# A change to a kernel

A Trainium2 kernel in Tile. Each change is traced through the code before it is run; then its result is given, and at the end why.

## The inputs

From the reference program:

~~~python
D_MODEL = 1024
BATCH = 1
SEQ = 1024
DEPTH = 2
GRID_W = 64
CTX_LEN = 256
NORM_EPS = 1e-6
NA_HEADS = 4
NA_HEAD_DIM = 64
NA_ROWS = 8
NA_COLS = 16
NA_QCOLS = 16
NA_KCOLS = NA_QCOLS + NA_COLS
NA_WIDTH = NA_HEADS * NA_HEAD_DIM
DF_HEADS = 4
DF_HEAD_DIM = 32
DF_WIDTH = DF_HEADS * 2 * DF_HEAD_DIM
DF_Q_BLOCK = 128
ROPE_BASE = 10000.0
SSM_HEADS = 8
SSM_HEAD_DIM = 64
SSM_D_INNER = SSM_HEADS * SSM_HEAD_DIM
SSM_GROUPS = 2
SSM_STATE = 128
SSM_CONV = 5
SSM_CHUNK = 128
SSM_CONV_DIM = SSM_D_INNER + 2 * SSM_GROUPS * SSM_STATE
D_MIX = NA_WIDTH + DF_WIDTH + SSM_D_INNER
IN_SPLITS = (NA_WIDTH, NA_WIDTH, NA_WIDTH, DF_WIDTH, DF_WIDTH, DF_WIDTH, SSM_D_INNER, SSM_CONV_DIM, 2 * SSM_HEADS)
IN_COLS = sum(IN_SPLITS)
D_FF = 2816
FFN_CONV = 3
kernel_name = 'hymba_style_na_diff_ssd_block'
~~~

The reference program's inputs, by name, type and shape:

~~~text
x: float32 [1, 1024, 1024]
c: float32 [1, 1024]
ctx: float32 [1, 256, 1024]
c_ctx: float32 [1024]
w_ada: float32 [2, 1024, 6144]
b_ada: float32 [2, 6144]
g_mix: float32 [2, 1024]
g_ffn: float32 [2, 1024]
w_in: float32 [2, 1024, 3088]
na_q_gain: float32 [2, 64]
na_k_gain: float32 [2, 64]
na_rpb: float32 [2, 4, 15, 31]
df_q_gain: float32 [2, 32]
df_k_gain: float32 [2, 32]
df_lambda: float32 [2, 4, 32]
df_subln: float32 [2, 64]
ssm_conv_w: float32 [2, 5, 1024]
ssm_conv_b: float32 [2, 1024]
ssm_dt_bias: float32 [2, 2, 8]
ssm_a_log: float32 [2, 2, 8]
ssm_d: float32 [2, 8]
ssm_norm: float32 [2, 512]
w_out: float32 [2, 1024, 1024]
ffn_w_up: float32 [2, 1024, 5632]
ffn_conv_w: float32 [2, 3, 2816]
ffn_conv_b: float32 [2, 2816]
ffn_w_down: float32 [2, 2816, 1024]
~~~

## The kernel

This version passes the check below. Parts that the changes do not touch are left out, as marked.

~~~python
from contextlib import ExitStack, contextmanager
import math
import numpy as np
import concourse.bass as bass
import concourse.tile as tile
from concourse import mybir
from concourse._compat import with_exitstack
F32 = mybir.dt.float32
F32R = mybir.dt.float32r
ACTF = mybir.ActivationFunctionType
ALU = mybir.AluOpType
AX = mybir.AxisListType
PSUM = bass.MemoryType.PSUM
DRAM = bass.MemoryType.DRAM
D = 1024
KT = 8
SEQ = 1024
CTX = 256
T = SEQ + CTX
NL = 2
GRID_W = 64
EPS = 1e-6
NF = 22
# ... lines 24 to 29 stand in the diff
V_CW = 0
V_CB = V_CW + 40
V_FW = V_CB + 8
V_FB = V_FW + 66
V_NAQ = V_FB + 22
V_NAK = V_NAQ + 1
V_DFQ = V_NAK + 1
V_DFK = V_DFQ + 1
V_SUB = V_DFK + 1
# ... lines 39 to 65 left out
def hybrid_kernel(ctx, tc, xin, cc, w_ada, bada, gmf, w_in, w_dt, w_out, w_up, w_dn, vec, cst, rope, nab, out):
    nc = tc.nc
    V, S, G, PE, SP = nc.vector, nc.scalar, nc.gpsimd, nc.tensor, nc.sync
    const = ctx.enter_context(tc.tile_pool(name="const", bufs=1))
# ... lines 70 to 91 left out
    w_p = ctx.enter_context(tc.tile_pool(name="w", bufs=3))
    mm_p = ctx.enter_context(tc.tile_pool(name="mm", bufs=3, space=PSUM))
    ps_p = ctx.enter_context(tc.tile_pool(name="ps", bufs=1, space=PSUM))
    dr = ctx.enter_context(tc.tile_pool(name="dr", bufs=1, space=DRAM))
    @contextmanager
    def prio(off):
        p0 = tc.cur_priority
        tc.cur_priority = p0 + off
        yield
        tc.cur_priority -= off
    def at_prio(gen, off):
        while True:
            with prio(off):
                if next(gen, "end") == "end":
                    return
            yield
    def phase(name, side="left"):
        return tc.tile_pool(name=name, bufs=1, side=side, reuse_waits="tile")
    bg = [iter(())]
    bg_rate = [1.0]
    bg_due = [0.0]
    def bg_step():
        bg_due[0] += bg_rate[0]
        while bg_due[0] >= 1.0:
            bg_due[0] -= 1.0
            next(bg[0], None)
    def bg_finish():
        for _ in bg[0]:
            pass
    cs = const.tile([128, NCST], F32, name="cs")
    SP.dma_start(out=cs, in_=cst)
    vc = const.tile([128, NL, NV], F32, name="vc")
    SP.dma_start(out=vc, in_=vec)
    ccs = const.tile([128, KT, 2], F32, name="ccs")
    SP.dma_start(out=ccs, in_=cc)
    bad = const.tile([128, NL, 48], F32, name="bad")
    SP.dma_start(out=bad, in_=bada)
    gm = const.tile([128, NL, 2, KT], F32, name="gm")
    SP.dma_start(out=gm, in_=gmf)
# ... lines 131 to 137 left out
    sil = ccs
    act(out=sil, in_=ccs, func=ACTF.Silu)
    sil4 = const.tile([128, KT, 4], F32R, name="sil4")
    V.tensor_copy(out=sil4[:, :, 0:2], in_=sil)
    V.tensor_tensor(out=sil4[:, :, 2:4], in0=sil, in1=sil4[:, :, 0:2].bitcast(F32), op=ALU.subtract)
    mods = [const.tile([128, 6, KT, 2], F32, name=f"mods{l}") for l in range(NL)]
    amod = [const.tile([128, 2, KT, 2], F32, name=f"amod{l}") for l in range(NL)]
    ALLC = [(0, 512), (512, 512), (1024, 256)]
    MAINC = ALLC[:2]
    hH = [[None] * 3 for _ in range(KT)]
    hL = [[None] * 3 for _ in range(KT)]
    hp = [None, None]
    def open_h(nm):
        hp[0] = ExitStack()
        hp[1] = hp[0].enter_context(tc.tile_pool(name=nm, bufs=1, side="right", reuse_waits="tile"))
    def close_h():
        hp[0].close()
    def new_h(ci=None):
        h_p = hp[1]
        for i, (_, n) in enumerate(ALLC):
            if ci is None or ci == i:
                for k in range(KT):
                    hH[k][i] = h_p.tile([128, n], F32R, tag=f"hH{k}_{i}", name=f"hH{k}_{i}")
                    hL[k][i] = h_p.tile([128, n], F32R, tag=f"hL{k}_{i}", name=f"hL{k}_{i}")
    def hsl(hx, k, t0, n):
        ci = t0 // 512
        o = t0 - ALLC[ci][0]
        return hx[k][ci][:, o:o + n]
    def load_raw(src, pool=None):
        w = (pool or w_p).tile([128, 1024], F32, tag="wr", name="wr", bufs=6 if pool else 2)
        SP.dma_start(out=w, in_=src)
        return w
    def load_w(src, eng=None):
        wr = load_raw(src)
# ... lines 172 to 176 left out
    def mmt(n=512):
        return mm_p.tile([128, 512], F32, tag="mm", name="mm")
    def pst(tag, bufs):
        return ps_p.tile([128, 512], F32, tag=tag, name=tag, bufs=bufs)
    def split(out_h, out_l, src, eng=None):
        S.copy(out=out_h, in_=src)
        (eng or V).tensor_tensor(out=out_l, in0=src, in1=out_h.bitcast(F32), op=ALU.subtract)
    def ada_half(l, s, e, split_w, pool=None):
        pa = pst("o", 1)
        nr = 4 if split_w else 2
        for j in range(4):
            src = w_ada[l, j * 256:(j + 1) * 256, s * 1024 + e * 512:s * 1024 + (e + 1) * 512] \
                .rearrange("(k p) c -> p k c", k=2)
            if split_w:
                ws = load_w(src, V)
            else:
                ws = (load_raw(src, pool),)
            for i, w in enumerate(ws):
                for kk in range(2):
                    k = 2 * j + kk
                    st = sil4[:, k] if split_w else sil[:, k]
                    PE.matmul(pa[0:nr, :], st, w[:, kk * 512:(kk + 1) * 512],
# ... lines 199 to 220 stand in the diff
            for e in range(2):
# ... lines 222 to 241 stand in the diff
        for _ in range(n):
            next(side[0], None)
    def side_finish():
        for _ in side[0]:
            pass
    def norm_temps(pool):
        tl = lambda nm, n=512: pool.tile([128, n], F32, name=nm)
        return dict(acc=[tl(f"acc{i}", n) for i, (_, n) in enumerate(ALLC)], sq=[tl("sq0"), tl("sq1")],
                    rv=tl("rv"), nt=[tl(f"nt{i}") for i in range(4)])
    def norm_sq(tmp, ci, k, xv):
        n = ALLC[ci][1]
        acc = tmp["acc"][ci][:, :n]
        if k == 0:
            act(out=acc, in_=xv, func=ACTF.Square)
        else:
            sq = tmp["sq"][k % 2][:, :n]
            act(out=sq, in_=xv, func=ACTF.Square)
            V.tensor_tensor(out=acc, in0=acc, in1=sq, op=ALU.add)
    def norm_apply(tmp, l, i, xt, ci):
        c0, n = ALLC[ci]
        w = 1 if c0 >= SEQ else 0
        acc = tmp["acc"][ci][:, :n]
        pm = pst("t", 2)
        PE.matmul(pm[:, :n], C(C_ONE), acc, start=True, stop=True)
        rs = acc
        rstd(rs, pm[:, :n], 1.0 / D, tmp["rv"][:, :n], tmp["sq"][0][:, :n])
        new_h(ci)
        for k in range(KT):
            t = tmp["nt"][k % len(tmp["nt"])][:, :n]
            V.tensor_tensor(out=t, in0=xt[k][:, c0:c0 + n], in1=rs, op=ALU.mult)
            act(out=t, in_=t, func=ACTF.Identity,
                scale=amod[l][:, i, k, w:w + 1], bias=mods[l][:, 3 * i, k, w:w + 1])
            oh, ol = hH[k][ci], hL[k][ci]
            V.tensor_copy(out=oh, in_=t)
            (G if k % 2 else V).tensor_tensor(out=ol, in0=t, in1=oh.bitcast(F32), op=ALU.subtract)
    def rstd(out, ps, scale, v, t=None):
# ... lines 278 to 286 left out
        V.scalar_tensor_tensor(out=out, in0=v, scalar=1.5, in1=out, op0=ALU.add, op1=ALU.mult)
    def proj_chunk(wh, wl, c0, n, evac):
        ps = mmt()
        for k in range(KT):
            ks = slice(k * 128, (k + 1) * 128)
            r = hsl(hH, k, c0, n)
            PE.matmul(ps[:, :n], wh[:, ks], r, start=(k == 0), stop=False)
            PE.matmul(ps[:, :n], wh[:, ks], hsl(hL, k, c0, n), start=False, stop=False)
            PE.matmul(ps[:, :n], wl[:, ks], r, start=False, stop=(k == KT - 1))
        evac(ps[:, :n], c0, n)
        bg_step()
    def proj(src, chunks, evac):
        wh, wl = load_w(src)
        for c0, n in chunks:
            proj_chunk(wh, wl, c0, n, evac)
    def proj_many(srcs, chunks, evacs):
        ws = [load_w(x) for x in srcs]
        for c0, n in chunks:
            for (wh, wl), ev in zip(ws, evacs):
                proj_chunk(wh, wl, c0, n, ev)
    def proj_tm(src2, tiles, evac):
        w2 = [load_w(s) for s in src2]
        for t in tiles:
            ps = mmt()
            for k in range(KT):
                wh, wl = w2[k // 4]
                ks = slice((k % 4) * 256, (k % 4 + 1) * 256)
                th, tl = hsl(hH, k, t * 128, 128), hsl(hL, k, t * 128, 128)
                PE.matmul(ps[:, :256], th, wh[:, ks], start=(k == 0), stop=False)
                PE.matmul(ps[:, :256], th, wl[:, ks], start=False, stop=False)
                PE.matmul(ps[:, :256], tl, wh[:, ks], start=False, stop=(k == KT - 1))
            evac(ps[:, :256], t)
            bg_step()
    ud = [dr.tile([8, 128, T], F32, name=f"ud{l}") for l in range(NL)]
    zd = [dr.tile([4, 128, T], F32, name=f"zd{l}") for l in range(NL)]
    qkd = [dr.tile([2, 2, 2, 128, T], F32, name=f"qkd{l}") for l in range(NL)]
    nqd = [dr.tile([2, 2, 2, 128, T], F32, name=f"nqd{l}") for l in range(NL)]
    nvd = [dr.tile([T, 256], F32, name=f"nvd{l}") for l in range(NL)]
    ydd = [dr.tile([8, 2, 128, T], F32, name=f"ydd{l}") for l in range(NL)]
    xtd = [dr.tile([10, 128, 512], F32, name=f"xtd{l}") for l in range(NL)]
    std = [dr.tile([10, 128, 512], F32, name=f"std{l}") for l in range(NL)]
    pvd = [dr.tile([2, 10, 128, 512], F32, name=f"pvd{l}") for l in range(NL)]
    xd = dr.tile([KT, 128, SEQ], F32, name="xd")
    def dfproj(l, dfv, qchunks, lam, gq, gnq, sub, lam_init):
        NT = 10
        with phase(f"dp_{l}", "right") as p:
# ... lines 333 to 339 left out
            V.tensor_reduce(out=ls, in_=lp, axis=AX.X, op=ALU.add)
# ... lines 341 to 343 left out
            V.tensor_scalar(out=lam, in0=lam, scalar1=lam_init, scalar2=None, op0=ALU.add)
# ... lines 345 to 347 left out
            def dfqk(iq, b):
                gain = gq if iq == 0 else vcol(l, V_DFK)
                def ev(ps, c0, n):
                    tl = lambda nm, bufs=2, dt=F32: p.tile([128, 512], dt, tag=nm, name=nm, bufs=bufs)[:, :n]
                    oh, ol = tl("qoh", 2, F32R), tl("qol", 2, F32R)
                    qs, sq, rs, qn = tl("qs"), ol.bitcast(F32), tl("qrs"), tl("qn")
                    act(out=sq, in_=ps, func=ACTF.Square)
                    pm = pst("t", 2)[:, :n]
                    PE.matmul(pm, C(C_BD32), sq, start=True, stop=True)
                    rstd(rs, pm, 1.0 / 32, oh.bitcast(F32), sq)
                    V.scalar_tensor_tensor(out=qn, in0=ps, scalar=gain, in1=rs, op0=ALU.mult, op1=ALU.mult)
                    if c0 < SEQ:
                        pr = pst("t", 2)[:, :n]
                        PE.matmul(pr, C(C_ROPE), qn, start=True, stop=True)
                        G.tensor_tensor(out=qn, in0=qn, in1=rp[:, 0, c0:c0 + n], op=ALU.mult)
                        V.tensor_tensor(out=qs, in0=pr, in1=rp[:, 1, c0:c0 + n], op=ALU.mult)
                        V.tensor_tensor(out=qn, in0=qn, in1=qs, op=ALU.add)
                    split(oh, ol, qn)
                    SP.dma_start(out=qkd[l][iq, b, 0, :, c0:c0 + n], in_=oh.bitcast(F32))
                    SP.dma_start(out=qkd[l][iq, b, 1, :, c0:c0 + n], in_=ol.bitcast(F32))
# ... lines 368 to 374 left out
    def mixer(l):
        full = l == 0
        qchunks = ALLC if full else MAINC
        NT = 10
        ph = ExitStack()
        keep = ph.enter_context(phase(f"keep{l}"))
        dts = keep.tile([128, NT, 16], F32, name="dts")
        la = keep.tile([128, NT, 16], F32, name="la")
        ecs = keep.tile([128, NT, 16], F32, name="ecs")
# ... lines 384 to 388 left out
        with phase(f"m1_{l}") as p:
            pads = []
            for i in range(2):
# ... lines 392 to 394 left out
                pads.append(pd)
            def xbc_ev(b):
                pd = pads[b % 2]
                def ev(ps, c0, n):
                    o = 2 + c0 if c0 < SEQ else 1030
                    S.copy(out=pd[:, o:o + n], in_=ps)
                return ev
            def xbc_conv(b):
# ... lines 403 to 405 left out
                V.tensor_scalar(out=a, in0=pd[:, 0:1284], scalar1=vcol(l, cw), scalar2=vcol(l, V_CB + b),
                                op0=ALU.mult, op1=ALU.add)
                for j in range(1, 5):
                    V.scalar_tensor_tensor(out=a, in0=pd[:, j:j + 1284], scalar=vcol(l, cw + j), in1=a,
                                           op0=ALU.mult, op1=ALU.add)
                act(out=a, in_=a, func=ACTF.Silu)
                SP.dma_start(out=ud[l][b, :, 0:SEQ], in_=a[:, 0:SEQ])
                SP.dma_start(out=ud[l][b, :, SEQ:T], in_=a[:, 1028:1284])
            MARK(nc, f'xbc{l}')
            proj_many([w_in[l, B_XBC + b] for b in range(2)], ALLC, [xbc_ev(b) for b in range(2)])
# ... lines 416 to 420 left out
            for b in range(2, 8):
                proj(w_in[l, B_XBC + b], ALLC, xbc_ev(b))
# ... lines 423 to 425 left out
        da = ExitStack()
        dfv = da.enter_context(phase(f"dfv{l}")).tile([128, NT, 256], F32, name="dfv")
        with phase(f"sw{l}") as sp:
          dte = sp.tile([128, NT, 16], F32, name="dte")
          tot = sp.tile([128, NT, 16], F32, name="tot")
          with phase(f"dtp{l}") as p:
            MARK(nc, f'dt{l}')
            wdr = p.tile([128, KT, 16], F32, name="wdr")
            SP.dma_start(out=wdr, in_=w_dt[l].rearrange("p (k c) -> p k c", k=KT))
            wdt = p.tile([128, KT, 32], F32R, name="wdt")
            V.tensor_copy(out=wdt[:, :, 0:16], in_=wdr)
            V.tensor_tensor(out=wdt[:, :, 16:32], in0=wdr, in1=wdt[:, :, 0:16].bitcast(F32), op=ALU.subtract)
            dt32 = p.tile([32, T], F32, name="dt32")
            for c0, n in ALLC:
                ps = mmt()
                for k in range(KT):
                    PE.matmul(ps[0:32, :n], wdt[:, k], hsl(hH, k, c0, n), start=(k == 0), stop=False)
                    PE.matmul(ps[0:32, :n], wdt[:, k], hsl(hL, k, c0, n), start=False, stop=(k == KT - 1))
                V.tensor_copy(out=dt32[:, c0:c0 + n], in_=ps[0:32, :n])
            pd_ = pst("t", 2)
            for t in range(NT):
                PE.matmul(pd_[:, t * 16:(t + 1) * 16], dt32[:, t * 128:(t + 1) * 128], C(C_I16, 16, 32),
                          start=True, stop=True)
            sm = lambda nm: p.tile([128, NT, 16], F32, name=nm)
            x0, ax, e, u, lu, um, eq = [sm(nm) for nm in ("sx", "sax", "se", "su", "slu", "sum_", "seq")]
            V.tensor_tensor(out=x0, in0=pd_[:, 0:160].rearrange("p (t c) -> p t c", t=NT),
                            in1=vc[:, l, V_DTB:V_DTB + 16].unsqueeze(1).to_broadcast([128, NT, 16]), op=ALU.add)
# ... lines 453 to 455 left out
            V.tensor_scalar(out=u, in0=e, scalar1=1.0, scalar2=None, op0=ALU.add)
            act(out=lu, in_=u, func=ACTF.Ln)
            V.tensor_scalar(out=um, in0=u, scalar1=-1.0, scalar2=None, op0=ALU.add)
            V.tensor_scalar(out=eq, in0=um, scalar1=0.0, scalar2=None, op0=ALU.is_equal)
            V.tensor_tensor(out=um, in0=um, in1=eq, op=ALU.add)
            V.reciprocal(out=um, in_=um)
            V.tensor_tensor(out=lu, in0=lu, in1=um, op=ALU.mult)
            V.tensor_tensor(out=lu, in0=lu, in1=eq, op=ALU.add)
            V.tensor_tensor(out=lu, in0=lu, in1=e, op=ALU.mult)
            V.scalar_tensor_tensor(out=dts, in0=x0, scalar=0.0, in1=lu, op0=ALU.max, op1=ALU.add)
            ea = p.tile([128, 16], F32, name="ea")
            act(out=ea, in_=vc[:, l, V_ALOG:V_ALOG + 16], func=ACTF.Exp)
            V.scalar_tensor_tensor(out=la, in0=dts, scalar=-1.0, in1=ea.unsqueeze(1).to_broadcast([128, NT, 16]),
                                   op0=ALU.mult, op1=ALU.mult)
            lam2 = la.rearrange("p t c -> p (t c)")
            for dst, mf, mb in ((dte, C_SE, C_PE), (ecs, C_PI, C_SI), (tot, C_ONE, None)):
                pm = pst("t", 2)
                PE.matmul(pm[:, 0:160], C(mf), lam2, start=True, stop=True)
                v = pm[:, 0:160].rearrange("p (t c) -> p t c", t=NT)
                if mb is None:
                    act(out=dst, in_=v, func=ACTF.Exp)
                else:
                    act(out=dst[:, :, 0:8], in_=v[:, :, 0:8], func=ACTF.Exp)
                    pm2 = pst("t", 2)
                    PE.matmul(pm2[:, 0:160], C(mb), lam2, start=True, stop=True)
                    v2 = pm2[:, 0:160].rearrange("p (t c) -> p t c", t=NT)
                    act(out=dst[:, :, 8:16], in_=v2[:, :, 8:16], func=ACTF.Exp)
            V.tensor_tensor(out=dte, in0=dte, in1=dts, op=ALU.mult)
          if True:
            p = sp
            MARK(nc, f'sweep{l}')
            ssd_states(l, p, dte, tot, full)
            MARK(nc, f'z{l}')
            silu_tables()
            def zblk(b):
                def ev(ps, c0, n):
                    z = p.tile([128, 512], F32, tag="z", name="z", bufs=2)
                    act(out=z[:, :n], in_=ps, func=ACTF.Silu)
                    SP.dma_start(out=zd[l][b, :, c0:c0 + n], in_=z[:, :n])
                proj(w_in[l, B_Z + b], qchunks, ev)
            for b in range(4):
                zblk(b)
                side_step(3)
# ... lines 499 to 507 stand in the diff
            gain = gnq if iq == 0 else vcol(l, V_NAK)
            def ev(ps, c0, n):
                tl = lambda nm, dt=F32, bufs=2: np_.tile([128, 512], dt, tag=nm, name=nm, bufs=bufs)[:, :n]
                qs, ol = tl("aqs"), tl("aqsq", F32R)
                sq = ol.bitcast(F32)
                act(out=sq, in_=ps, func=ACTF.Square)
                pm = pst("t", 2)[:, :n]
                PE.matmul(pm, C(C_BD64), sq, start=True, stop=True)
                oh = tl("aoh", F32R)
                rstd(sq, pm, 1.0 / 64, oh.bitcast(F32))
                V.scalar_tensor_tensor(out=qs, in0=ps, scalar=gain, in1=sq, op0=ALU.mult, op1=ALU.mult)
                if iq == 0 and c0 < SEQ:
                    ohv = oh.rearrange("p (j r c) -> p r j c", j=4, r=8)
                    olv = ol.rearrange("p (j r c) -> p r j c", j=4, r=8)
                    qv = qs.rearrange("p (r j c) -> p r j c", j=4, r=8)
                else:
                    ohv, olv, qv = oh, ol, qs
                S.copy(out=ohv, in_=qv)
                G.tensor_tensor(out=olv, in0=qv, in1=ohv.bitcast(F32), op=ALU.subtract)
                SP.dma_start(out=nqd[l][iq, b, 0, :, c0:c0 + n], in_=oh.bitcast(F32))
                SP.dma_start(out=nqd[l][iq, b, 1, :, c0:c0 + n], in_=ol.bitcast(F32))
            proj(w_in[l, (B_NAQ, B_NAK)[iq] + b], ALLC if iq else qchunks, ev)
        MARK(nc, f'naproj{l}')
        for b in range(2):
# ... lines 532 to 539 stand in the diff
        def df_stream():
            ks = {}
            units = [(b, qt, hh) for b in range(2) for qt in range(10 if full else 8) for hh in range(2)]
            held = {}
# ... lines 544 to 550 stand in the diff
                ks[b] = t
            def load_q(b, qt):
                t = p.tile([128, 4, 128], F32R, tag="qst", name="qst", bufs=2)
                for j in range(4):
                    SP.dma_start(out=t[32 * j:32 * j + 32].bitcast(F32),
                                 in_=qkd[l][0, b, j % 2, :, qt * 128:qt * 128 + 128]
                                 .rearrange("(m d) t -> d m t", m=4))
                qst[b, qt] = t
            def keys(qt):
                k0, nk = (0, T) if qt < 8 else (SEQ, CTX)
                return k0, nk, [(c, min(512, nk - c)) for c in range(0, nk, 512)]
            def scores(b, qt, hh):
                if b not in ks:
                    load_k(b)
                if (b, qt) not in qst:
                    load_q(b, qt)
                k0, nk, kch = keys(qt)
                es = []
                sums = p.tile([128, 2], F32, tag="sums", name="sums", bufs=4)
                for m in range(2):
                    mi = hh * 2 + m
# ... lines 572 to 578 stand in the diff
                    nm = p.tile([128, 1], F32, tag="nm", name="nm", bufs=4)
                    V.tensor_reduce(out=nm, in_=mx[:, 0:len(kch)], axis=AX.X, op=ALU.max, negate=True)
                    act(out=e[:, 0:nk], in_=e[:, 0:nk], func=ACTF.Exp, bias=nm, accum_out=sums[:, m:m + 1])
                    es.append(e)
                V.reciprocal(out=sums, in_=sums)
                r1 = p.tile([128, 1], F32, tag="r1", name="r1", bufs=4)
                V.tensor_tensor(out=r1, in0=sums[:, 1:2], in1=lam, op=ALU.mult)
                G.tensor_scalar(out=es[1][:, 0:nk], in0=es[1][:, 0:nk], scalar1=r1, scalar2=1.0,
                                op0=ALU.mult, op1=ALU.mult)
                V.scalar_tensor_tensor(out=es[0][:, 0:nk], in0=es[0][:, 0:nk], scalar=sums[:, 0:1],
                                       in1=es[1][:, 0:nk], op0=ALU.mult, op1=ALU.subtract)
                held[b, qt, hh] = es[0]
            def turn(b, qt, hh):
                k0, nk, kch = keys(qt)
                e0 = held[b, qt, hh]
                ac = []
                for c, n in kch:
                    at = p.tile([128, n], F32, tag=f"at{n}", name="at", bufs=n // 128)
                    tp = pst("t", 2)
                    for i in range(n // 128):
                        PE.transpose(tp[:, i * 128:(i + 1) * 128], e0[:, c + i * 128:c + (i + 1) * 128], ident)
                    S.copy(out=at[:, :n], in_=tp[:, :n])
                    ac.append(at)
                held[b, qt, hh] = ac
            def values(b, qt):
                g0, gn = (qt // 4 * 4, 4) if qt < 8 else (8, 2)
                qi = qt - g0
                if qi == 0:
                    po[b] = pst("o", 1)
                k0, nk, kch = keys(qt)
                nkt = nk // 128
                for kt in range(nkt):
                    for hh in range(2):
                        hd = 2 * b + hh
                        PE.matmul(po[b][64 * hh:64 * hh + 64, qi * 128:(qi + 1) * 128],
                                  dfv[:, k0 // 128 + kt, hd * 64:(hd + 1) * 64],
# ... lines 615 to 624 left out
                pm = pst("t", 2)[:, :n]
                PE.matmul(pm, C(C_BD64), sq, start=True, stop=True)
                rstd(sq, pm, 1.0 / 64, oh.bitcast(F32))
                V.scalar_tensor_tensor(out=sq, in0=pv, scalar=sub, in1=sq, op0=ALU.mult, op1=ALU.mult)
                split(oh, sq, sq, G)
                SP.dma_start(out=ydd[l][2 + b, 0, :, c0:c0 + n], in_=oh.bitcast(F32))
                SP.dma_start(out=ydd[l][2 + b, 1, :, c0:c0 + n], in_=sq)
            for i in range(len(units) + 1):
                if i < len(units):
                    scores(*units[i])
                if i > 0:
                    b, qt, hh = units[i - 1]
                    turn(b, qt, hh)
# ... lines 638 to 645 stand in the diff
            nv = nv_p.tile([128, 256], F32, tag="nv", name="nv", bufs=2)
            S.copy(out=nv, in_=ps)
            SP.dma_start(out=nvd[l][t * 128:(t + 1) * 128, :], in_=nv)
        proj_tm([w_in[l, B_NAV], w_in[l, B_NAV + 1]], range(NT), evn)
        bg[0] = iter(())
        nvx.close()
# ... lines 652 to 672 stand in the diff
        return a.rearrange("p (h d) -> p h d", h=8)
    def bc8(a, c, d):
        return a[:, c, 8 * d:8 * d + 8].unsqueeze(2).to_broadcast([128, 8, 64])
    def ssd_states(l, p, dte, tot, full):
        order = [8, 9] + list(range(8))
        prev = None
        for i, c in enumerate(order):
            ux = p.tile([128, 6, 128], F32, tag="ux", name="ux", bufs=2)
            SP.dma_start(out=ux, in_=ud[l][0:6, :, c * 128:(c + 1) * 128].rearrange("b p t -> p b t"))
            xt = p.tile([128, 512], F32, tag="xt", name="xt", bufs=2)
            bt = p.tile([128, 256], F32, tag="bt", name="bt", bufs=2)
            tp = pst("t", 2)
            for j in range(4):
                PE.transpose(tp[:, j * 128:(j + 1) * 128], ux[:, j], ident)
            S.copy(out=xt, in_=tp)
            if c < 8 or full:
                SP.dma_start(out=xtd[l][c], in_=xt)
            tp = pst("t", 2)
            for j in range(2):
                PE.transpose(tp[:, j * 128:(j + 1) * 128], ux[:, 4 + j], ident)
            S.copy(out=bt, in_=tp[:, 0:256])
            for d in range(2):
# ... lines 695 to 697 left out
                G.tensor_tensor(out=v8(xw), in0=v8(xt), in1=bc8(dte, c, d), op=ALU.mult)
                st = pst("s", 2)
                for g in range(2):
                    PE.matmul(st[:, g * 256:(g + 1) * 256], bt[:, g * 128:(g + 1) * 128],
# ... lines 702 to 706 left out
                else:
                    nxt = p.tile([128, 512], F32, tag="pf", name="pf", bufs=2)
                    if prev is None:
                        V.tensor_copy(out=nxt, in_=st)
                    else:
                        V.tensor_tensor(out=v8(nxt), in0=v8(prev), in1=bc8(tot, c, 0), op=ALU.mult)
                        V.tensor_tensor(out=nxt, in0=nxt, in1=st, op=ALU.add)
                    prev = nxt
                    if order[i + 1] < 8 or full:
                        SP.dma_start(out=pvd[l][0, order[i + 1]], in_=nxt)
        prev = None
        for c in range(9, 0, -1):
            sb = p.tile([128, 512], F32, tag="sb", name="sb", bufs=2)
            SP.dma_start(out=sb, in_=std[l][c])
            if prev is not None:
                nxt = p.tile([128, 512], F32, tag="pf", name="pf", bufs=2)
                G.tensor_tensor(out=v8(nxt), in0=v8(prev), in1=bc8(tot, c, 1), op=ALU.mult)
                G.tensor_tensor(out=nxt, in0=nxt, in1=sb, op=ALU.add)
            else:
                nxt = sb
            prev = nxt
            if c - 1 < 8 or full:
                SP.dma_start(out=pvd[l][1, c - 1], in_=nxt)
    def ssd_out(l, p, c, dts, la, ecs):
# ... lines 731 to 739 left out
        SP.dma_start(out=ux, in_=ud[l][:, :, t0:t0 + 128].rearrange("b p t -> p b t"))
        xt = p.tile([128, 512], F32, tag="xt", name="xt", bufs=1)
        SP.dma_start(out=xt, in_=xtd[l][c])
# ... lines 743 to 746 left out
        xd = []
        for d in range(2):
            t = p.tile([128, 512], F32, tag=f"xd{d}", name="xd", bufs=1)
            G.tensor_tensor(out=v8(t), in0=v8(xt), in1=bc8(dts, c, d), op=ALU.mult)
            xd.append(t)
        pcb = pst("s", 2)
        for g in range(2):
            PE.matmul(pcb[:, g * 128:(g + 1) * 128], ux[:, 4 + g], ux[:, 6 + g], start=True, stop=True)
        cbm = []
        for nm, mk in (("cbu", C_PI), ("cbl", C_SI)):
            t = p.tile([128, 2, 128], F32, tag=nm, name=nm, bufs=1)
            V.tensor_tensor(out=t, in0=pcb[:, 0:256].rearrange("p (g i) -> p g i", g=2),
                            in1=C(mk).unsqueeze(1).to_broadcast([128, 2, 128]), op=ALU.mult)
            cbm.append(t)
        offs = []
        for d in dirs:
            po = pst("s", 2)
            for g in range(2):
                PE.matmul(po[:, g * 256:(g + 1) * 256], ux[:, 6 + g], pv[d][:, g * 256:(g + 1) * 256],
                          start=True, stop=True)
            yo = p.tile([128, 512], F32, tag=f"yo{d}", name="yo", bufs=1)
            V.tensor_tensor(out=v8(yo), in0=v8(po), in1=bc8(ecs, c, d), op=ALU.mult)
            offs.append(yo)
        if len(offs) == 2:
            G.tensor_tensor(out=offs[0], in0=offs[0], in1=offs[1], op=ALU.add)
        Ms = [None, None]
        def decay(g):
            pd = pst("s", 2)
            for hh in range(4):
                h = 4 * g + hh
                mf = p.tile([128, 128], F32, tag="mf", name="mf", bufs=4)
                G.tensor_scalar(out=mf, in0=C(C_SE), scalar1=la[:, c, h:h + 1], scalar2=1.0, op0=ALU.mult,
                                op1=ALU.mult)
                PE.matmul(pd[:, hh * 128:(hh + 1) * 128], mf, C(C_PI), start=True, stop=False)
                mb = p.tile([128, 128], F32, tag="mf", name="mb", bufs=4)
                G.tensor_scalar(out=mb, in0=C(C_PE), scalar1=la[:, c, 8 + h:9 + h], scalar2=1.0, op0=ALU.mult,
                                op1=ALU.mult)
                PE.matmul(pd[:, hh * 128:(hh + 1) * 128], mb, C(C_SI), start=False, stop=True)
            mm_ = p.tile([128, 2, 4, 128], F32, tag="M", name="M", bufs=2)
            act(out=mm_[:, 1], in_=v4(pd), func=ACTF.Exp)
            for d in range(2):
                V.tensor_tensor(out=mm_[:, d], in0=mm_[:, 1],
                                in1=cbm[d][:, g].unsqueeze(1).to_broadcast([128, 4, 128]), op=ALU.mult)
            Ms[g] = mm_
        py = [None]
        def out_pair(g):
            if g == 0:
                py[0] = pst("o", 1)
# ... lines 795 to 809 left out
        py = py[0]
        y = p.tile([128, 4, 128], F32, tag="y", name="y", bufs=1)
        zt = p.tile([128, 4, 128], F32, tag="zt", name="zt", bufs=1)
        SP.dma_start(out=zt, in_=zd[l][:, :, t0:t0 + 128].rearrange("b p t -> p b t"))
# ... lines 814 to 816 left out
        V.tensor_tensor(out=y, in0=y, in1=zt, op=ALU.mult)
        act(out=zt, in_=y, func=ACTF.Square)
        pm = pst("s", 2)
# ... lines 820 to 832 left out
    def ssd_all(l, p, dts, la, ecs, full):
        n = 10 if full else 8
        gs = [ssd_out(l, p, c, dts, la, ecs) for c in range(n)]
        next(gs[0])
        yield
        for c in range(n):
            next(gs[c])
            yield
            next(gs[c])
            yield
            if c + 1 < n:
                next(gs[c + 1])
                yield
            next(gs[c], None)
            yield
    KCOL = [0, 8, 24, 32]
    def natt(l, p, full):
# ... lines 850 to 865 left out
                kk = p.tile([128, T], F32R, tag=f"nk{e}", name="nk")
# ... lines 867 to 882 left out
        def scores(b, t, e):
            loc = t < 8
            nk = 640 if loc else 256
# ... lines 886 to 920 left out
        def turn(b, t, e):
            nk = 640 if t < 8 else 256
# ... lines 923 to 931 left out
        def values(b, t):
# ... lines 933 to 939 left out
            vw, vx, _ = kv[b]
            po = pst("s", 2)[:, 0:128]
            for kt in range(nkt):
                for e in range(2):
                    hs = slice(64 * e, 64 * e + 64)
# ... lines 945 to 948 left out
                    PE.matmul(po[hs, :], vv, held[b, t, e][:, kt * 128:(kt + 1) * 128],
# ... lines 950 to 958 left out
            if qi == (3 if loc else 1):
                c0, gw = (g * 512, 512) if loc else (SEQ, CTX)
                SP.dma_start(out=ydd[l][b, 0, :, c0:c0 + gw], in_=yh[:, 0:gw].bitcast(F32))
                SP.dma_start(out=ydd[l][b, 1, :, c0:c0 + gw], in_=yl[:, 0:gw])
# ... lines 963 to 966 left out
        for i in range(len(units) + 1):
# ... lines 968 to 974 left out
            yield
    def ffn(l, xt):
        full = l == 0
        chunks = ALLC if full else MAINC
        last = l == NL - 1
        with phase(f"ffn{l}") as p:
# ... lines 981 to 984 left out
            W = 1282 if full else 1024
            def gate_ev(f):
                pad = pads[f % 2]
                def ev(ps, c0, n):
                    o = 1 + c0 if c0 < SEQ else 1027
                    S.copy(out=pad[:, o:o + n], in_=ps)
                return ev
            def up(f, gate_done=False):
                pad = pads[f % 2]
                if not gate_done:
                    proj(w_up[l, 2 * f], chunks, gate_ev(f))
                a = p.tile([128, 1282], F32, tag="fa", name="fa", bufs=1)
                fw = V_FW + 3 * f
                V.tensor_scalar(out=a[:, :W], in0=pad[:, 0:W], scalar1=vcol(l, fw), scalar2=vcol(l, V_FB + f),
                                op0=ALU.mult, op1=ALU.add)
                for j in range(1, 3):
                    V.scalar_tensor_tensor(out=a[:, :W], in0=pad[:, j:j + W], scalar=vcol(l, fw + j), in1=a[:, :W],
                                           op0=ALU.mult, op1=ALU.add)
                act(out=a[:, :W], in_=a[:, :W], func=ACTF.Silu)
                gh = p.tile([128, T], F32R, tag="gh", name="gh", bufs=3)
                gl = p.tile([128, T], F32R, tag="gl", name="gl", bufs=3)
# ... lines 1006 to 1012 left out
                proj(w_up[l, 2 * f + 1], chunks, evv)
                return gh, gl
            def down(f0, hid, fin):
                tmp = None
                if fin and not last:
                    e0 = p.tile([128, T], F32R, tag="gh", name="gh", bufs=3).bitcast(F32)
                    e1 = p.tile([128, T], F32R, tag="gl", name="gl", bufs=3).bitcast(F32)
                    fa = p.tile([128, 1282], F32, tag="fa", name="fa", bufs=1)
                    tmp = dict(acc=[pads[0][:, 0:512], pads[0][:, 512:1024], pads[1][:, 0:256]],
                               sq=[pads[1][:, 256:768], pads[1][:, 768:1280]], rv=fa[:, 0:512],
                               nt=[e0[:, 0:512], e1[:, 0:512], e0[:, 512:1024], e1[:, 512:1024]])
                ws = [load_w(w_dn[l, (f0 + i) * 128:(f0 + i + 1) * 128, :]) for i in range(len(hid))]
                steps = [(o, c) for o in range(KT) for c in chunks]
                if fin:
                    steps = [(o, c) for c in chunks for o in range(KT)]
                for o, (c0, n) in steps:
                    os_ = slice(o * 128, (o + 1) * 128)
                    ps = mmt()[:, :n]
                    for i, (gh, gl) in enumerate(hid):
                        wh, wl = ws[i]
                        PE.matmul(ps, wh[:, os_], gh[:, c0:c0 + n], start=(i == 0), stop=False)
                        PE.matmul(ps, wh[:, os_], gl[:, c0:c0 + n], start=False, stop=False)
                        PE.matmul(ps, wl[:, os_], gh[:, c0:c0 + n], start=False, stop=(i == len(hid) - 1))
                    w = 1 if c0 >= SEQ else 0
                    xv = xt[o][:, c0:c0 + n]
                    V.scalar_tensor_tensor(out=xv, in0=ps, scalar=mods[l][:, 5, o, w:w + 1], in1=xv,
                                           op0=ALU.mult, op1=ALU.add)
                    if fin and last:
                        SP.dma_start(out=out[o * 128:(o + 1) * 128, c0:c0 + n], in_=xv)
                    elif fin:
                        ci = c0 // 512
                        if o == 0 and ci == 0:
                            exp_tables()
                        norm_sq(tmp, ci, o, xv)
                        if c0 < SEQ:
                            SP.dma_start(out=xd[o, :, c0:c0 + n], in_=xv)
                        if o == 1 and ci > 0:
                            norm_apply(tmp, l + 1, 0, xt, ci - 1)
                if fin and not last:
                    norm_apply(tmp, l + 1, 0, xt, 2)
            ws = [load_w(w_up[l, 0]), load_w(w_up[l, 2])]
            for ci, (c0, n) in enumerate(chunks):
                for f in range(2):
                    proj_chunk(*ws[f], c0, n, gate_ev(f))
            for f in range(0, NF, 2):
                hid = []
# ... lines 1059 to 1075 stand in the diff
                proj(w_out[l, o], [(c0, n)], ev)
                norm_sq(tmp, ci, o, xv)
                if ci > 0 and o == 1:
                    norm_apply(tmp, l, 1, xt, ci - 1)
        norm_apply(tmp, l, 1, xt, len(chunks) - 1)
    open_h("h0")
    with phase("n0") as p:
        x0 = [p.tile([128, T], F32, name=f"x0_{k}") for k in range(KT)]
        tmp = norm_temps(p)
        for k in range(KT):
            SP.dma_start(out=x0[k][:, 0:512], in_=xin[:, k, 0:512])
        MARK(nc, 'ada0')
        for _ in ada_stream(0, range(2), False, p):
            pass
        for c0, n in ALLC[1:]:
            for k in range(KT):
                SP.dma_start(out=x0[k][:, c0:c0 + n], in_=xin[:, k, c0:c0 + n])
        MARK(nc, 'norm0')
        exp_tables()
        for ci, (c0, n) in enumerate(ALLC):
            for k in range(KT):
                norm_sq(tmp, ci, k, x0[k][:, c0:c0 + n])
        for ci in range(3):
            norm_apply(tmp, 0, 0, x0, ci)
    for l in range(NL):
        mixer(l)
        with phase(f"x{l}") as xp:
            xt = [xp.tile([128, T], F32, name=f"xt{l}_{k}") for k in range(KT)]
# ... lines 1104 to 1110 stand in the diff
    close_h()
_INS = ['xin', 'cc', 'w_ada', 'bada', 'gmf', 'w_in', 'w_dt', 'w_out', 'w_up', 'w_dn', 'vec', 'cst', 'rope', 'nab']
_OUTS = [((1024, 1024), 'float32')]
def _consts():
    f = np.float32
    c = np.zeros((128, NCST), f)
    i = np.arange(128)
    c[:, C_ID:C_ID + 128] = np.eye(128, dtype=f)
    c[:, C_ONE:C_ONE + 128] = 1.0
# ... lines 1120 to 1140 left out
def _na_index():
# ... lines 1142 to 1151 left out
    ws = np.clip(qc - 8, 0, GRID_W - 16)
    ok = (kr >= rs) & (kr < rs + wr) & (kc >= ws) & (kc < ws + 16)
    dr = np.clip(kr - r + 7, 0, 14)
    dc = np.clip(kc - qc, -15, 15) + 15
    return ok, dr, dc
def _layout(inp):
# ... lines 1158 to 1161 left out
    a['xin'] = xc.T.reshape(KT, 128, T).transpose(1, 0, 2)
    a['cc'] = np.stack([g['c'][0], g['c_ctx']], -1).reshape(KT, 128, 2).transpose(1, 0, 2)
    a['w_ada'] = g['w_ada']
    a['bada'] = g['b_ada'].reshape(NL, 48, 128).transpose(2, 0, 1)
    a['gmf'] = np.stack([g['g_mix'], g['g_ffn']], 1).reshape(NL, 2, KT, 128).transpose(3, 0, 1, 2)
    def blocks(w):
        n = w.shape[-1] // 128
        return w.reshape(NL, KT, 128, n, 128).transpose(0, 3, 2, 1, 4).reshape(NL, n, 128, 1024)
# ... lines 1170 to 1175 left out
    a['w_dt'] = sdt.reshape(NL, KT, 128, 16).transpose(0, 2, 1, 3).reshape(NL, 128, 128)
    a['w_out'] = blocks(g['w_out'])
# ... lines 1178 to 1186 left out
    for off, nm, n in ((V_NAQ, 'na_q_gain', 64), (V_NAK, 'na_k_gain', 64), (V_DFQ, 'df_q_gain', 32),
                       (V_DFK, 'df_k_gain', 32), (V_SUB, 'df_subln', 64)):
        vec[:, :, off] = g[nm][:, pp % n].T
    for q in range(4):
        vec[:, :, V_DSK + q] = g['ssm_d'][:, 2 * q + pp // 64].T
# ... lines 1192 to 1197 left out
    ok, dr, dc = _na_index()
    a['nab'] = np.where(ok, g['na_rpb'][:, :, dr, dc], f(NBIG))
    return a
def kernel(**inputs):
# ... lines 1202 to 1207 left out
    for name in _INS:
        a = np.ascontiguousarray(lay[name])
        arrays[f"in_{name}_dram"] = a
        args.append(nc.dram_tensor(f"in_{name}_dram", a.shape, mybir.dt.from_np(a.dtype), kind="ExternalInput").ap())
    for i, (shape, dtype) in enumerate(_OUTS):
        dt = mybir.dt.from_np(np.dtype(dtype))
        args.append(nc.dram_tensor(f"out_{i}_dram", shape, dt, kind="ExternalOutput").ap())
# ... lines 1215 to 1217 left out
    return np.ascontiguousarray(r.results[0]["out_0_dram"].T)[None]
~~~

## The check

Each version is built for the chip and then run in the instruction-level simulator with its race detector on. The run must end, and the outputs must be finite and agree with the reference within bounds. A version can fail by a data race, a semaphore race, a deadlock, NaN or inf, wrong values, a read of memory that it has not written, or a refusal by the build. The simulator fills memory that was never written with NaN and refuses most reads of bytes that still belong to an earlier tile. Tile gives a tile its slot at its first write; tiles of one tag take their slots in the order in which the code first writes them, while other ready work may be reordered; a deadlock over slots is found when the kernel is built. The race detector takes semaphore waits and drains, with what follows from them, as order. Queue order serves between TensorE's matmuls and transposes, except in the row-tile case below; on another engine it does not order a compute instruction's write after an earlier compute instruction's read, whatever the distance. It also counts as data races, when nothing orders them, two engines on one PSUM bank and 32-partition quadrant, reads included; two matmuls from different row tiles of one tiling mode into one bank and quadrant; and two Pool instructions in which different Q7 cores both read or both write the same 16 partitions, the cores being counted from each operand's start partition. A wait on an engine's compute instruction covers its earlier compute instructions. Most reads of SBUF or PSUM bytes last written under another tensor's name are refused, padding included.

## Change 1, to the kernel above

~~~diff
--- before.py
+++ after.py
@@ -24,6 +24,7 @@
 NBIG = -1e30
 EB = 5
 SR = 1.4
+NE = 5
 PA = 4000
 PD = 0
 MARK = lambda *a: None
@@ -199,22 +200,22 @@
                               start=(k == 0 and i == 0), stop=(k == KT - 1 and i == len(ws) - 1))
             if j < 3:
                 yield
-        ada_finish(l, s, e, pa, nr)
+        ada_finish(l, s, 4 * e, 4, pa, nr)
         yield
-    def ada_finish(l, s, e, pa, nr):
+    def ada_finish(l, s, k0, nk, pa, nr):
         row = const.tile([4, 512], F32, tag="arow", name="arow")
-        V.tensor_copy(out=row[0:nr], in_=pa[0:nr, :])
+        V.tensor_copy(out=row[0:nr, 0:nk * 128], in_=pa[0:nr, 0:nk * 128])
         pm = pst("t", 2)
-        for k in range(4):
+        for k in range(nk):
             PE.matmul(pm[:, 2 * k:2 * k + 2], row[0:nr, k * 128:(k + 1) * 128], C(C_S2, 2, nr), start=True, stop=True)
-        ks = slice(4 * e, 4 * e + 4)
-        V.tensor_tensor(out=mods[l][:, s, ks], in0=pm[:, 0:8].rearrange("p (k r) -> p k r", r=2),
-                        in1=bad[:, l, s * 8 + 4 * e:s * 8 + 4 * e + 4].unsqueeze(2).to_broadcast([128, 4, 2]),
+        ks = slice(k0, k0 + nk)
+        V.tensor_tensor(out=mods[l][:, s, ks], in0=pm[:, 0:2 * nk].rearrange("p (k r) -> p k r", r=2),
+                        in1=bad[:, l, s * 8 + k0:s * 8 + k0 + nk].unsqueeze(2).to_broadcast([128, nk, 2]),
                         op=ALU.add)
         if s in (1, 4):
             i = 0 if s == 1 else 1
             V.scalar_tensor_tensor(out=amod[l][:, i, ks], in0=mods[l][:, s, ks], scalar=1.0,
-                                   in1=gm[:, l, i, ks].unsqueeze(2).to_broadcast([128, 4, 2]),
+                                   in1=gm[:, l, i, ks].unsqueeze(2).to_broadcast([128, nk, 2]),
                                    op0=ALU.add, op1=ALU.mult)
     def ada_stream(l, sections, split_w=True, pool=None):
         for s in sections:
@@ -222,20 +223,23 @@
                 yield from ada_half(l, s, e, split_w, pool)
     def ada_native(pool, todo):
         def loads(l, s, e):
-            return [load_raw(w_ada[l, j * 256:(j + 1) * 256, s * 1024 + e * 512:s * 1024 + (e + 1) * 512]
-                             .rearrange("(k p) c -> p k c", k=2), pool) for j in range(4)]
-        todo = [(l, s, e) for l, s in todo for e in range(2)]
+            ws = []
+            for j in range(2):
+                w = pool.tile([128, 4, 256], F32, tag="wa", name="wa", bufs=4)
+                SP.dma_start(out=w, in_=w_ada[l, j * 512:(j + 1) * 512, s * 1024 + e * 256:s * 1024 + (e + 1) * 256]
+                             .rearrange("(k p) c -> p k c", k=4))
+                ws.append(w)
+            return ws
+        todo = [(l, s, e) for l, s in todo for e in range(4)]
         nxt = loads(*todo[0])
-        yield
         for i, (l, s, e) in enumerate(todo):
             ws = nxt
+            if i + 1 < len(todo):
+                nxt = loads(*todo[i + 1])
             pa = pst("s", 2)
             for k in range(KT):
-                PE.matmul(pa[0:2, :], sil[:, k], ws[k // 2][:, (k % 2) * 512:(k % 2 + 1) * 512],
-                          start=(k == 0), stop=(k == KT - 1))
-            if i + 1 < len(todo):
-                nxt = loads(*todo[i + 1])
-            ada_finish(l, s, e, pa, 2)
+                PE.matmul(pa[0:2, 0:256], sil[:, k], ws[k // 4][:, k % 4], start=(k == 0), stop=(k == KT - 1))
+            ada_finish(l, s, 2 * e, 2, pa, 2)
             yield
     side = [iter(())]
     def side_step(n=1):
@@ -499,9 +503,10 @@
             side_finish()
             exp_tables()
         sd = ExitStack()
-        bg[0] = ssd_all(l, sd.enter_context(phase(f"ts{l}")), dts, la, ecs, full)
+        bg[0] = ssd_all(l, sd.enter_context(phase(f"ts{l}", "right")), dts, la, ecs, full)
         bg_rate[0] = SR
         dfproj(l, dfv, qchunks, lam, gq, gnq, sub, lam_init)
+        ksp = [da.enter_context(phase(f"dk{l}"))]
         npx = ExitStack()
         np_ = npx.enter_context(phase(f"np_{l}", "right"))
         def naqk(iq, b):
@@ -532,8 +537,8 @@
             naqk(1, b)
             naqk(0, b)
         bg_finish()
+        npx.close()
         sd.close()
-        npx.close()
         nvx = ExitStack()
         nv_p = nvx.enter_context(phase(f"nv_{l}", "right"))
         p = da.enter_context(phase(f"da_{l}"))
@@ -544,7 +549,7 @@
             qst = {}
             po = {}
             def load_k(b):
-                t = (p if b == 0 else ksp[0]).tile([128, 4, T], F32R, tag="ks", name="ks")
+                t = ksp[0].tile([128, 4, T], F32R, tag="ks", name="ks")
                 for j in range(4):
                     SP.dma_start(out=t[32 * j:32 * j + 32].bitcast(F32),
                                  in_=qkd[l][1, b, j // 2].rearrange("(m d) t -> d m t", m=4))
@@ -572,7 +577,7 @@
                     e = p.tile([128, T], F32, tag="e", name="e", bufs=EB)
                     mx = p.tile([128, 4], F32, tag="mx", name="mx", bufs=4)
                     for ci, (c, n) in enumerate(kch):
-                        s_ = mmt()[:, :n]
+                        s_ = (mmt() if wide[0] else pst("s", 2))[:, :n]
                         PE.matmul(s_, qst[b, qt][:, mi], ks[b][:, mi, k0 + c:k0 + c + n], start=True, stop=True)
                         V.tensor_scalar(out=e[:, c:c + n], in0=s_, scalar1=1.0, scalar2=None,
                                         op0=ALU.mult, op1=ALU.max, accum_out=mx[:, ci:ci + 1])
@@ -638,8 +643,8 @@
                     if hh:
                         values(b, qt)
                 yield
-        ksp = [None]
-        dfs = at_prio(df_stream(), PD)
+        wide = [False]
+        dfs = df_stream()
         bg[0] = dfs
         bg_rate[0] = 1.0
         def evn(ps, t):
@@ -652,21 +657,28 @@
         close_h()
         MARK(nc, f'tail{l}')
         todo = [(0, 5), (1, 0), (1, 1)] if full else [(1, 2), (1, 3), (1, 4), (1, 5)]
+        wide[0] = True
         with phase(f"tn{l}", "right") as p2:
             nu = 40 if full else 32
-            ksp[0] = p2
-            streams = [(dfs, nu - NT), (natt(l, p2, full), nu), (at_prio(ada_native(p2, todo), PA), 2 * len(todo))]
+            nd = 29 if full else 25
+            streams = [(dfs, nd - NT), (natt(l, p2, full), nu), (at_prio(ada_native(p2, todo), PA), 4 * len(todo))]
             total = max(n for _, n in streams)
             done = [0] * len(streams)
-            for i in range(total + 2):
+            for i in range(total):
                 for j, (g, n) in enumerate(streams):
-                    while done[j] * total <= i * n and done[j] <= n:
+                    while done[j] * total < (i + 1) * n:
                         done[j] += 1
-                        if next(g, "end") == "end":
-                            done[j] = n + 1
-            for g, _ in streams:
+                        next(g, None)
+            for g, _ in streams[1:]:
                 for _ in g:
                     pass
+        wide[0] = False
+        bg[0] = dfs
+        bg_rate[0] = (nu + 1 - nd) / NE
+        open_h(f"h{l + 1}")
+        out_early(l)
+        bg_finish()
+        bg_rate[0] = 1.0
         da.close()
         ph.close()
     def v8(a):
@@ -1059,17 +1071,39 @@
                 for i in range(2):
                     hid.append(up(f + i, f == 0))
                 down(f, hid, f == NF - 2)
+    xe = dr.tile([NE, 128, 512], F32, name="xe")
+    def load_y(l, ci):
+        c0, n = ALLC[ci]
+        new_h(ci)
+        for k in (4, 5, 6, 7, 0, 1, 2, 3):
+            for e in range(2):
+                SP.dma_start(out=(hH, hL)[e][k][ci].bitcast(F32), in_=ydd[l][k, e, :, c0:c0 + n])
+    def x_src(l, o, c0, n):
+        return xin[:, o, c0:c0 + n] if l == 0 else xd[o, :, c0:c0 + n]
+    def out_early(l):
+        load_y(l, 0)
+        with phase(f"oe{l}", "right") as p:
+            for o in range(NE):
+                xv = p.tile([128, 512], F32, tag="xv", name="xv", bufs=2)
+                SP.dma_start(out=xv, in_=x_src(l, o, 0, 512))
+                def ev(ps, c0, n):
+                    V.scalar_tensor_tensor(out=xv, in0=ps, scalar=mods[l][:, 2, o, 0:1], in1=xv,
+                                           op0=ALU.mult, op1=ALU.add)
+                proj(w_out[l, o], [(0, 512)], ev)
+                SP.dma_start(out=xe[o], in_=xv)
     def outproj(l, xt, tmp):
         chunks = ALLC if l == 0 else MAINC
         for ci, (c0, n) in enumerate(chunks):
             w = 1 if c0 >= SEQ else 0
-            new_h(ci)
-            for k in (2, 3, 4, 5, 6, 7, 0, 1):
-                for e in range(2):
-                    SP.dma_start(out=(hH, hL)[e][k][ci].bitcast(F32), in_=ydd[l][k, e, :, c0:c0 + n])
-            for o in range(KT):
+            if ci == 0:
+                for o in range(NE):
+                    SP.dma_start(out=xt[o][:, 0:512], in_=xe[o])
+                    norm_sq(tmp, 0, o, xt[o][:, 0:512])
+            else:
+                load_y(l, ci)
+            for o in range(0 if ci else NE, KT):
                 xv = xt[o][:, c0:c0 + n]
-                SP.dma_start(out=xv, in_=xin[:, o, c0:c0 + n] if l == 0 else xd[o, :, c0:c0 + n])
+                SP.dma_start(out=xv, in_=x_src(l, o, c0, n))
                 def ev(ps, c0, n, o=o, xv=xv):
                     V.scalar_tensor_tensor(out=xv, in0=ps, scalar=mods[l][:, 2, o, w:w + 1], in1=xv,
                                            op0=ALU.mult, op1=ALU.add)
@@ -1104,7 +1138,6 @@
             MARK(nc, f'out{l}')
             with phase(f"n2_{l}") as p:
                 tmp = norm_temps(p)
-                open_h(f"h{l + 1}")
                 outproj(l, xt, tmp)
             MARK(nc, f'ffn{l}')
             ffn(l, xt)
~~~

### Trace

**Step 1, the hunks in order.**
- `NE = 5` is added.
- `ada_finish` takes `k0, nk` in place of `e`. It touches `row`, `pm`, `mods`, `amod`.
- `ada_native` uses quarter sections, with a new tag `wa` of 4 buffers `[128,4,256]`. Loads move before the matmuls and the first bare `yield` goes.
- Pool `ts{l}` moves to the right side, and a new left pool `dk{l}` is held by `da`.
- `npx.close()` and `sd.close()` swap.
- `load_k` always uses `ksp[0]`, one slot of tag `ks`.
- Scores use `mmt()` or `pst("s", 2)`, by `wide`.
- The tail stops `dfs` early, opens `h{l+1}`, runs `out_early` and then finishes `dfs`.
- New are DRAM tile `xe`, `load_y`, `x_src` and `out_early`. `outproj` reads `xe` for chunk 0, and the later `open_h` goes.

**Step 2, `ada_finish`.** The old caller passes `4 * e, 4`: `row[0:nr, 0:512]`, four matmuls, `pm[:, 0:8]`, and `ks` 0..3 or 4..7, as before. The new caller passes `2 * e, 2` for e = 0..3. `pa[0:2, 0:256]` goes to `row[0:2, 0:256]`, k = 0 and 1 read columns 0..255, and `pm[:, 0:4]` becomes `[128,2,2]`. `bad` gives two columns broadcast to `[128,2,2]`. The slices 0:2, 2:4, 4:6, 6:8 cover all eight. Nothing reads an unwritten part of `row`.

**Step 3, `ada_native` loads.** For j = 0, rows 0..511 become p, k, c with k = 4, so `ws[0][:, k]` is row block k. For k = 5, `ws[1][:, 1]` is rows 640..767, which matches `sil[:, 5]`. Columns `s*1024 + e*256` match `k0 = 2e`. Could four `wa` slots deadlock? On trip 0, two tiles are held and two more load. On trip 1, the tiles for trip 2 need the slots of trip 0, whose readers are matmuls earlier in the code. No cycle arises. On the last trip no load is made. Yields number `4 * len(todo)`: 12 or 16, as the streams table says, and `streams[1:]` is drained anyway.

**Step 4, side stacks.** Right side: h, `ts`, then `dp_` opened and closed inside `dfproj`, then `np_`. The closes are `npx`, `sd`, so last in, first out. Then `nv_` opens and closes, `close_h()`, `tn` opens and closes, h of l+1 opens, `oe` opens and closes. Left side: keep, dfv, dk, da_. `da.close()` unwinds da_, dk, dfv, and `ph` unwinds keep. Opens and closes of h are h0/close, h1/close, h2/final close. The removed `open_h` is replaced one for one.

Does `ts`, growing under an open `np_`, matter? `const` already gets `mods` and `arow` tiles after `w` was opened above it, so growth under a later pool is a form this code uses with success; the Trainium skill does not say how pools are sized.

**Step 5, the single `ks` slot.** b = 0 and b = 1 used different pools, and now they share one slot. For l = 0, `units` 0..19 are b = 0, and `scores(1,0,0)` at i = 20 calls `load_k(1)`. Every read of `ks[0]` is in `scores` of i ≤ 19, earlier in the code; `turn` and `values` read `held` and `dfv`. The new load therefore waits only for earlier work. The four DMAs fill partitions 0..127 with 4 × T columns. The old tile for b = 1 lay in `p2`, which now closes before `dfs` ends; the new pool stays open to `da.close()`.

**Step 6, is chunk 0 of `ydd` complete at `out_early`?** This is the central question. `proj_tm` calls `bg_step` ten times at rate 1.0, and any residue r in [0,1) still gives at least one step each, so at least 10. The tail loop with n = 19, total = 40 ends at i = 39 with `done * 40 < 40 * 19` false, so exactly 19 more: 29 steps, i = 0..28. At i = 28, `units[27]` is b = 1, index 7, so qt 3, hh 1. `values(1,3)` is run and closes the group with qi = 3.

For l = 1, nd = 25, n = 15, total = 32. The last i is 24, and `units[23]` is b = 1, index 7, again qt 3, hh 1. The store sits in left-out lines, whose visible part is `ydd[l][2 + b, 0, :, c0:c0 + n]`, and a group has `gn` = 4 for qt < 8. Rows 2 and 3, columns 0..511, are thus stored before `load_y(l, 0)`. Rows 0 and 1 come from `natt`, drained by `streams[1:]`. Rows 4..7 come from `ssd_all`, finished by `bg_finish()`. All are reads after writes in code order on a DRAM tile, and Tile's semaphores order those; no queue order is relied on.

**Step 7, the rest of `dfs`.** Total yields are nu + 1 = 41. Twelve remain at rate 12/5 = 2.4: five `proj` calls take 2, 2, 3, 2, then 2 or 3 by rounding, and `bg_finish()` takes whatever is left. For l = 1 it is eight at 1.6. `load_y(l, 1)` and `load_y(l, 2)` come later in `outproj`, after all stores.

**Step 8, PSUM.** The banks are mm 3, t 2, o 1, s 2: eight, unchanged. During `proj_tm` and `out_early`, scores take `s`. The ssd stream is finished before the first, natt and ada before the second. Each `s_` is written by its matmul and read by the next VectorE instruction, so two slots suffice for three key chunks. `po[1]` for qt 4..7 takes `o`, with no other user then. In the tail, `wide[0] = True` leaves `s` to natt and ada, as formerly.

**Step 9, `out_early` data.** `mods[0][:, 2]` is needed at l = 0. The tail's `todo` has (0,5) and layer 1 only, so section 2 comes from the side stream; its start is in left-out lines, and `side_finish()` runs before `dfproj`. For l = 1, (1,2) is in the drained ada stream. `ev` reads `xv` and `o` while that trip is current. The `xv` tile is filled by DMA, updated in place and stored to `xe[o]`. `xe` is bound before the loop over `l` starts. `xd` for l = 1 is written by `ffn(0)` for columns below SEQ; the local `xd = []` is only in `ssd_out`.

**Step 10, `outproj` chunk 0.** `xt[o][:, 0:512]` for o = 0..4 comes from `xe`, and `norm_sq` with k = 0 initialises `acc`. Then o = 5, 6, 7 use `hH[k][0]` from `out_early`, in a pool still open; `new_h(1)` replaces only index 1. `norm_apply(..., 0)` at ci = 1, o = 1 calls `new_h(0)` after the last reader of the old tiles. Chunk 0 uses w = 0, matching `0:1`. The layer 1 write of `xe` follows the layer 0 reads, which Tile tracks.

**Step 11, space.** Two places grow. Under `np_`, `dk` (20 KiB) plus `np_` (12 KiB) replaces a peak of `dp_`, at least 20 KiB of temporaries plus the rope tile. Under `oe`, 4 KiB stands where `nv` had 2 KiB beside the same h, da_ and ks. The exact totals need left-out tiles. Visible parts come to roughly 204 and 205 KiB against about 208. The tail itself shrinks: `wa` is 16 KiB against 24, and the second `ks` is gone.

**Step 12, weighing.** No fault was found in order, shapes, slots or pool nesting. The riskiest new access is `load_y(l, 0)` while the rest of `dfs` is pending. It is closed by `nd = 29 if full else 25`, which lands just after `values(1, 3)`. What remains is SBUF room that cannot be added up exactly. The forecast is a pass.

Verdict before the run: it passes the check (chance of passing: 82 in 100).

### Result

The version passed the check.

## Why change 1 passed

A near version produced NaN or inf:

~~~text
NonfiniteError: ydd0_99 has 65536 nan elements, 100%
~~~

From that version to this one:

~~~diff
--- before.py
+++ after.py
@@ -661,5 +661,5 @@
         with phase(f"tn{l}", "right") as p2:
             nu = 40 if full else 32
-            nd = 28 if full else 24
+            nd = 29 if full else 25
             streams = [(dfs, nd - NT), (natt(l, p2, full), nu), (at_prio(ada_native(p2, todo), PA), 4 * len(todo))]
             total = max(n for _, n in streams)
@@ -675,5 +675,5 @@
         wide[0] = False
         bg[0] = dfs
-        bg_rate[0] = (nu - nd) / NE
+        bg_rate[0] = (nu + 1 - nd) / NE
         open_h(f"h{l + 1}")
         out_early(l)
~~~

The weak point is `load_y(l, 0)` in `out_early`, which reads `ydd` while `dfs` is unfinished. Row 3, columns 0 to 511, is stored only when `values(1, 3)` closes its group.

Each `next` runs one trip of `df_stream`. `values(1, 3)` runs on the trip after `units[27]` is scored in layer 0, and after `units[23]` in layer 1. That takes 29 and 25 trips. `proj_tm` gives ten, and `streams = [(dfs, nd - NT), ...` gives the other 19 or 15, so `nd = 29 if full else 25` is the smallest count that works.

The near version had 28 and 24. In layer 0 its last trip was i = 27, which ran `scores(1, 3, 1)` and `turn(1, 3, 0)`; `turn(1, 3, 1)` and `values(1, 3)` both belong to the next trip. The load was then traced ahead of the store, so there was no earlier write to wait for. The message fits: `ydd0` is layer 0, and 65536 = 128 × 512 is one whole `load_y` transfer. It does not name the row; `ydd[0][3]` is likely. That layer 1 would break the same way is not run.

The deciding rule comes from the code: a generator trip that has not run has issued nothing. The check's text adds that unwritten memory holds NaN. The `nu + 1 - nd` edit only spreads the remaining 12 or 8 trips, and `bg_finish()` drains any rest.

On a chip. No chip run of this version is shown, and a pass in the simulator leaves that open.

The trace in hindsight. Step 6 decided it: 10 + 19 and 10 + 15 trips, ending just after `values(1,3)`; the recount agrees. One phrase there is false: "The store sits in left-out lines". Both `ydd[l][2 + b, ...]` stores are printed; what is left out is the condition and setup before them.

Step 7's sequence "2, 2, 3, 2" holds only if `bg_due[0]` starts near zero, which the printed lines do not show; nothing depends on it.

Step 11's "204 and 205 KiB" rested on left-out tiles and on an estimate; the pass settles that the build found room. Step 9 leaned on the left-out start of the side stream for section 2, and step 4 on pools growing under a later one; the pass shows no fault from either in the simulator.

To carry over. When a consumer is moved ahead of the end of a generator that stores its input, count the trips up to the one that issues the last needed store, including a one-trip lag between scoring and storing, and compare with the trips actually taken for each layer.
